# A change to a kernel

A Trainium2 kernel in raw Bass. Each change is traced through the code before it is run; then its result is given, and at the end why.

## The inputs

From the reference program:

~~~python
D_MODEL = 2048
BATCH = 1
SEQ = 256
DEPTH = 1
PLE_DIM = 256
MIX_WIDTH = D_MODEL
LRU_WIDTH = MIX_WIDTH // 2
LRU_BLOCKS = 16
LRU_BLOCK_DIM = LRU_WIDTH // LRU_BLOCKS
CONV_WIDTH = 4
LRU_C = 8.0
HEAD_DIM = 64
N_HEADS = (MIX_WIDTH - LRU_WIDTH) // HEAD_DIM
N_KV = 4
HEADS_PER_KV = N_HEADS // N_KV
KV_W = N_KV * HEAD_DIM
CMP_LEN = 32
CMP_STRIDE = 16
CMP_HIDDEN = 256
SEL_BLOCK = 64
N_SELECT = 16
N_LOCAL_FORCED = 2
WINDOW = 512
Q_BLOCK = 128
SEL_Q_CHUNK = 32
N_BUCKETS = 32
MAX_DISTANCE = 128
D_FF = 4 * D_MODEL
NORM_EPS = 1e-6
NEG_INF = -1e30
FORCE_SCORE = 1e4
IN_SIZES = (LRU_WIDTH, LRU_WIDTH, N_HEADS * HEAD_DIM, KV_W, KV_W, KV_W, KV_W, KV_W, KV_W, 3 * N_HEADS)
IN_DIM = sum(IN_SIZES)
SPLIT_POINTS = tuple(int(v) for v in np.cumsum(IN_SIZES)[:-1])
DEPTH_2 = 2
N_EVEN = (DEPTH_2 + 1) // 2
N_ODD = DEPTH_2 // 2
SB_HEADS = 8
SB_HEAD_DIM = 128
SB_WIDTH = SB_HEADS * SB_HEAD_DIM
SB_BLOCK = 128
GLA_HEADS = 8
GLA_DK = 64
GLA_DV = 128
GLA_GATE_RANK = 16
def setup_inputs(seed=0):
    out = dict(first_inputs(seed))
    for name, value in second_inputs(seed + 1).items():
        if name != "x":
            out[name + "_2"] = value
    return out
def setup_inputs(seed=0):
    import zlib
    import numpy as np
    out = dict(_drawn_inputs(seed))
    spreads = {}
    factors = {'lru_ba': 8.0,
     'lru_bx': 8.0,
     'cmp_pe_k': 4.219,
     'b_gate_2': 2.683,
     'gla_norm_gain_2': 8.0,
     's5_lambda_re_2': 8.0,
     's5_b_re_2': 2.994,
     's5_b_im_2': 3.067,
     's5_c_re_2': 2.982,
     's5_c_im_2': 3.005}
    for name, (base, spread) in spreads.items():
        noise = np.random.default_rng([zlib.crc32(name.encode()), seed]).standard_normal(out[name].shape)
        drawn = base * np.exp(spread * noise) if base else spread * noise
        out[name] = __import__('jax').numpy.asarray(drawn.astype(out[name].dtype))
    for name, factor in factors.items():
        out[name] = (out[name] * factor).astype(out[name].dtype)
    return out
~~~

## The kernel

This version passes the check below. Parts that the changes do not touch are left out, as marked.

~~~python
import numpy as np
import math
from contextlib import ExitStack
import concourse.bass as bass
from concourse import mybir
F32 = mybir.dt.float32
FR = mybir.dt.float32r
ALU = mybir.AluOpType
ACT = mybir.ActivationFunctionType
AX = mybir.AxisListType
P = 128
T = 256
D = 2048
DT = D // P
HALF = 8
EPS = 1e-6
KB = 1024
LT = 8
NH, NG, HD = 16, 4, 64
NCMP = 15
# ... lines 21 to 42 left out
    at, table = 0, {}
# ... lines 44 to 52 left out
COL, NCOL = {}, 0
# ... lines 54 to 56 left out
def build(nc, plan, x_t, stream, columns, p_t, lru_w, onehot, rel_bias, toeplitz, sb_mask, gla_masks,
          gate_up, s5_b, s5_c, out):
    PH, NPAIRS = phases(plan)
    sems = {}
    ctx = ExitStack()
    def sem(name):
        if name not in sems:
            sems[name] = ctx.enter_context(nc.semaphore(name))
        return sems[name]
    BASE = 16640
    def at(name, kib, shape, dtype=F32):
        return nc.alloc_sbuf_tensor_at(name, shape, dtype, offset=BASE + int(kib * KB))
    res = at("res", 0, [P, DT, T])
    act = at("act", 16, [P, DT, 2 * T], FR)
    w_raw = at("w_raw", 48, [P, 4, HALF * P])
    w_hi = at("w_hi", 64, [P, 4, HALF * P], FR)
    w_lo = at("w_lo", 80, [P, 4, HALF * P], FR)
    low = at("low", 96, [P, 2, T])
    ev = at("ev", 98, [P, 2, T])
    fv = at("fv", 100, [P, 2, T])
    sg = at("sg", 102, [P, 2, T])
    rms = at("rms", 104, [P, T])
    ssum = at("ssum", 105, [P, T])
    rstd = at("rstd", 106, [P, T])
    cols = at("cols", 107, [P, NCOL])
    eps_col = at("eps_col", 110.5625, [P, 1])
    lru_c = at("lru_c", 110.59375, [P, LT])
# ... lines 84 to 88 left out
    neg_upper = at("neg_upper", 112.25, [P, P])
    A = 112.75
    z = at("z", A, [P, 49, T])
    lru_x = at("lru_x", A + 38, [P, LT, T])
# ... lines 93 to 99 stand in the diff
    rel = at("rel", A + 73.5, [33, NH])
    rel_rows = at("rel_rows", A + 76, [NH, 384])
    blk = at("blk", A + 78, [P, 2, 16, NG * NCMP])
    blk_s = at("blk_s", A + 46, [P, 2, 16, 2 * NG * NCMP], FR)
    hid = at("hid", A + 62, [P, 2, 2, NG * NCMP])
    k_cmp = at("k_cmp", A + 63, [P, NG * NCMP])
    v_cmp = at("v_cmp", A + 64, [NCMP, NG * HD])
# ... lines 107 to 113 left out
    stat = at("stat", A + 50, [P, 256])
# ... lines 115 to 117 left out
    sq = at("sq", A + 54, [P, DT, T])
    pj = at("pj", A, [P, DT, T])
    act_g = at("act_g", A + 54, [P, DT, 2 * T], FR)
# ... lines 121 to 165 left out
    def col(name, n=None):
        a, b = COL[name]
        return cols[:, a:b] if n is None else cols[:, a + n:a + n + 1]
    def gain2(layer, which):
        return lambda k: col("norms2", 64 * layer + 16 * which + k)
    bank = [ctx.enter_context(nc.psum_tensor(f"bank{w}", [P, 512], F32)) for w in range(2)]
# ... lines 172 to 190 left out
    acts = [n for n in ["in1", "out1", "mlp", "gate", "in2", "out2", "ffn0", "glu", "ffn1"]
            if n in ("mlp", "ffn0", "ffn1") and n in plan
            or n in ("in1", "out1") and "mix1" in plan or n == "gate" and "ple" in plan
            or n in ("in2", "out2") and "mix2" in plan or n == "glu" and "s5" in plan]
    ACTS = {n: k for k, n in enumerate(acts)}
    adds = [n for n in ["post1", "post_mlp", "gate", "post2", "post_ffn0", "post_s5", "post_ffn1"]
            if n in NORM or n == "gate" and "ple" in plan]
    ADDS = {n: DT * (k + 1) for k, n in enumerate(adds)}
    before = {"in1": 0, "mlp": ADDS.get("post1", 0), "gate": ADDS.get("post_mlp", 0),
              "in2": ADDS.get("gate", 0), "ffn0": ADDS.get("post2", 0), "s5": ADDS.get("post_ffn0", 0),
# ... lines 201 to 207 stand in the diff
    SQUARED, n_ = {}, 0
    for name_ in order:
        if not name_.startswith("post"):
            SQUARED[name_] = n_
            n_ += 8 if name_ in ("lru", "nsa") else DT
    YSQ = {name_: k * (2 * (DT - 1) + 1) for k, name_ in enumerate(POSTS)}
# ... lines 214 to 223 left out
    hi_ready, lo_ready = sem("hi_ready"), sem("lo_ready")
    halves_used, low_copied, drained = sem("halves_used"), sem("low_copied"), sem("drained")
    act_hi, act_ready = sem("act_hi"), sem("act_ready")
    squared, y_squares, sum_spread = sem("squared"), sem("y_squares"), sem("sum_spread")
    root_taken, rstd_ready, scaled = sem("root_taken"), sem("rstd_ready"), sem("scaled")
    res_added = sem("res_added")
# ... lines 230 to 241 stand in the diff
        return lambda k: (res_added, before[name] - DT + k + 1) if before[name] else x_piece(k)
    def split_pair(i, step, evacuate, last=False):
        step(i, 3)
# ... lines 245 to 251 left out
    def run_phase(eng, name, step, evacuate, unroll=False, behind=None, alone=False, skip=0, tail=None, quiet=0, lone=None):
        a, b = PH[name]
        first = a
        a += skip
        end = b == NPAIRS
        if behind:
            if quiet:
                if a == 0:
                    split_pair(0, step, evacuate)
                    a = 1
                with eng.Fori(a, first + quiet) as i:
                    split_pair(i, step, evacuate)
                a = first + quiet
            def with_more(i, w):
                if lone and i == b - 1:
                    if w == 0:
                        lone(i)
                        behind(2 * (i - first))
                    return
                (tail if tail and i == b - 1 else evacuate)(i, w)
                behind(2 * (i - first) + w)
            for i in range(a, b):
                split_pair(i, step, with_more, alone and i == b - 1)
            return
        if unroll:
            for i in range(a, b):
                split_pair(i, step, evacuate, i == NPAIRS - 1)
            return
        if a == 0:
            split_pair(0, step, evacuate)
            a = 1
        with eng.Fori(a, b - 1 if end or tail else b) as i:
            split_pair(i, step, evacuate)
        if end or tail:
            split_pair(b - 1, step, tail or evacuate, end)
    def window(t, tile, p0, l2):
        v = t[p0:p0 + 64, tile, :].rearrange("p (n l) -> p n l", l=16)
        lo_ = v[:, 0:NCMP, l2:16:2].rearrange("p n l -> p l n")
        hi_ = v[:, 1:NCMP + 1, l2:16:2].rearrange("p n l -> p l n")
# ... lines 291 to 293 left out
        return v[:, :, size // 2:size] if second else v[:, :, 0:size // 2]
    block = ctx.enter_context(nc.Block())
    @block.sync
# ... lines 297 to 306 stand in the diff
        sp_eng.wait_ge(lo_ready, 4 * g0)
        sp_eng.wait_ge(sem("k_mm"), 1)
        sp_eng.wait_ge(sem("c_done"), 8)
        for q in range(4):
            load(g0, q)
        with sp_eng.Fori(g0 + 1, NPAIRS) as i:
            for q in range(4):
                sp_eng.wait_ge(lo_ready, 4 * i + (q - 3))
                load(i, q)
        for k in range(0, DT, 4):
            sp_eng.wait_ge(res_added, ADDS[adds[-1]] - DT + k + 4)
            sp_eng.dma_start(out.rearrange("(k p) t -> p k t", p=P)[:, k:k + 4, :], res[:, k:k + 4, :]).then_inc(sem("stored"), 16)
        sp_eng.wait_ge(sem("stored"), 64)
# ... lines 320 to 333 stand in the diff
                s.wait_ge(halves_used, 4 * i + (q - 3))
            a(w_hi[:, q, :], w_raw[:, q, :], ACT.Copy).then_inc(hi_ready, 1)
        def copy_low(i, w, n=T, src=bank):
            s.wait_ge(halves_used, 4 * i + (2 * w + 2))
            a(low[:, w, 0:n], src[w][:, n:2 * n], ACT.Copy).then_inc(low_copied, 1)
# ... lines 339 to 341 left out
        def lone_low(i):
            s.wait_ge(halves_used, 4 * i + 4)
            a(low[:, 0, :], bank[0][:, T:2 * T], ACT.Copy).then_inc(low_copied, 2)
        def norm(name, src, kt, sq_t, width, ready):
            n = NORM[name]
            for k in range(kt if ready else 0):
                s.wait_ge(*ready(k))
                a(sq_t[:, k, :], src[:, k, :], ACT.Square).then_inc(squared, 1)
            s.wait_ge(sum_spread, n + 1)
            a(rms[:, :], m[5][:, 0:T], ACT.Sqrt, bias=eps_col[:, :], scale=1.0 / width).then_inc(root_taken, 1)
        def root(name):
            s.wait_ge(sum_spread, NORM[name] + 1)
            a(rms[:, :], m[5][:, 0:T], ACT.Sqrt, bias=eps_col[:, :], scale=1.0 / D).then_inc(root_taken, 1)
        def root_table():
            a(no_use[:, :], eps_col[:, :], ACT.Sqrt)
        def enter_stage(post, pre, gain):
# ... lines 358 to 360 left out
            for k in range(DT):
                s.wait_ge(res_added, before[pre] - DT + k + 1)
                a(act[:, k, 0:T], res[:, k, :], ACT.Copy, scale=gain(k)).then_inc(act_hi, 1)
                a(y[:, k, :], res[:, k, :], ACT.Square).then_inc(squared, 1)
            hi(first + 1, 0)
            hi(first + 1, 1)
            root(pre)
            hi(first + 1, 2)
        def act_high(name, src, ready):
            for k in range(DT):
                s.wait_ge(*ready(k))
# ... lines 372 to 399 stand in the diff
                    a(lru_r[:, j, :], m[j % 2][:, 0:T], ACT.Sigmoid, bias=col("lru_ba", j)).then_inc(sem("lru_sig"), 1)
                    a(lru_i[:, j, :], m[j % 2][:, T:2 * T], ACT.Sigmoid, bias=col("lru_bx", j)).then_inc(sem("lru_sig"), 1)
                if u == 28:
                    s.wait_ge(sem("lru_vec"), 1)
                    a(lru_a[:, :, :], lru_r[:, :, :], ACT.Exp).then_inc(sem("lru_act"), 1)
                if u == 29:
# ... lines 406 to 412 stand in the diff
                    s.wait_ge(sem("lru_vec"), 3)
# ... lines 414 to 421 stand in the diff
            for lo_c, hi_c, off in ((128, 384, 127), (0, 128, 255)):
                src = bass.AP(toeplitz.tensor, off, [[383, P], [384 * P, NH], [1, hi_c - lo_c]])
                s.dma_start(bias[:, :, lo_c:hi_c], src).then_inc(sem("bias_loaded"), 16)
            s.wait_ge(sem("lru_vec"), 13)
            for kv in range(2):
                s.wait_ge(sem("blk_pe"), kv + 1)
                a(blk_s[:, kv, :, 0:60], blk[:, kv, :, :], ACT.Copy).then_inc(sem("blk_hi"), 1)
            s.wait_ge(sem("tok_mm"), 1)
            for tb in range(2):
                a(v_tok[:, tb, :, :], m[2 + tb][:, :].rearrange("p (a f) -> p a f", a=2), ACT.Copy).then_inc(sem("tok_cp"), 1)
            s.wait_ge(sem("tok_mm"), 2)
            a(g_tok[:, :, :], m[4][:, 0:96].rearrange("p (b c) -> p b c", b=2), ACT.Copy).then_inc(sem("tok_cp"), 1)
            def cmp_low(i, w):
                copy_low(i, w, 60)
                s.wait_ge(drained, 2 * i + w + 1)
                a(hid[:, i - PH["cmp"][0], w, :], ev[:, w, 0:60], ACT.Gelu_apprx_tanh).then_inc(sem("hid_ready"), 1)
            run_phase(s, "cmp", hi, cmp_low, unroll=True)
            s.wait_ge(sem("cmp_mm"), 1)
            a(k_cmp[:, :], m[0][:, 0:60], ACT.Copy).then_inc(sem("cmp_cp"), 1)
            a(v_cmp[:, :], m[1][0:NCMP, 0:256], ACT.Copy).then_inc(sem("cmp_cp"), 1)
            for k in range(8):
                a(lru_n[:, k, :], z[:, k, :], ACT.Square).then_inc(squared, 1)
            s.wait_ge(sem("cmp_vec"), 3)
            a(p_cmp[:, :, :], p_cmp[:, :, :], ACT.Exp).then_inc(sem("cmp_exp"), 1)
# ... lines 446 to 455 left out
            def att_copy(hh):
                if hh % 2 == 0:
                    s.wait_ge(sem("pct_mm"), hh // 2 + 1)
                    a(pt_cmp[:, (hh // 2) % 2, :, :], m[5][0:NCMP, :].rearrange("n (h t) -> n h t", h=2),
                      ACT.Copy).then_inc(sem("pct_cp"), 1)
# ... lines 461 to 477 left out
            norm("nsa", z[:, 8:16, :], 8, z[:, 24:32, :], LT * P, lambda k: (sem("o_cp"), 8))
# ... lines 479 to 482 left out
        def up1_low(i, w, src=bank):
# ... lines 484 to 488 left out
        def up2_low(i, w, src=bank):
# ... lines 490 to 544 left out
        if "ple" in plan:
            i0, g0 = PH["proj"][0], PH["gate"][0]
# ... lines 547 to 680 left out
        if "s5" in plan:
            norm("s5", res, DT, u5_sq, D, stream_ready("s5"))
            g0 = PH["glu"][0]
# ... lines 684 to 703 left out
            def gelu(b, n):
# ... lines 705 to 707 left out
                for i in range(4):
                    for even in range(2):
                        q0 = 64 * (i % 2) + 32 * even
                        src = (five_a, five_c)[b][2 * n + i // 2][q0:q0 + 32, 0:(k1 - k0) * width].rearrange("p (k c) -> p k c", c=width)
                        if even:
                            first, end, src = 128 * b, 128 * b + 128, src[:, :, 0:64]
                        else:
                            first, end, src = (127, 256, src) if b else (1, 126, src[:, :, 1:64])
# ... lines 716 to 763 left out
    def _(v):
        e = nc.vector
        steps = [0]
        def chain(ins):
            steps[0] += 1
            ins.then_inc(sem("dve_chain"), 1)
            v.wait_ge(sem("dve_chain"), steps[0])
        def lo(i, q):
            v.wait_ge(hi_ready, 4 * i + (q + 1))
            e.tensor_tensor(w_lo[:, q, :], w_raw[:, q, :], w_hi[:, q, :].bitcast(F32), ALU.subtract).then_inc(lo_ready, 1)
        def drain(i, w, dst, n=T, src=bank):
            v.wait_ge(low_copied, 2 * i + (w + 1))
            e.tensor_tensor(dst, src[w][:, 0:n], low[:, w, 0:n], ALU.add).then_inc(drained, 1)
        def lone_drain(i, dst):
            v.wait_ge(low_copied, 2 * i + 2)
            e.tensor_tensor(dst, bank[0][:, 0:T], low[:, 0, :], ALU.add).then_inc(drained, 2)
            v.wait_ge(drained, 2 * i + 2)
        def square_last():
            e.tensor_tensor(sq[:, DT - 1, :], y[:, DT - 1, :], y[:, DT - 1, :], ALU.mult).then_inc(last_square, 1)
        def add_residual(post, gain, low_part=None, between=None):
            n, base = NORM[post], DT * POSTS.index(post)
            v.wait_ge(root_taken, n + 1)
            e.reciprocal(rstd[:, :], rms[:, :]).then_inc(rstd_ready, 1)
            v.wait_ge(rstd_ready, n + 1)
            def scale(k):
                e.scalar_tensor_tensor(y[:, k, :], y[:, k, :], gain(k), rstd[:, :], ALU.mult, ALU.mult).then_inc(y_scaled, 1)
            scale(0)
            for k in range(DT):
# ... lines 792 to 794 left out
                e.tensor_tensor(res[:, k, :], res[:, k, :], y[:, k, :], ALU.add).then_inc(res_added, 1)
# ... lines 796 to 802 left out
        def enter_stage(post, post_gain, pre, gain):
            first = PH[FIRST[pre]][0]
            lo(first, 3)
            def low_part(k):
                v.wait_ge(act_hi, DT * ACTS[pre] + k + 1)
                e.scalar_tensor_tensor(act[:, k, T:2 * T], res[:, k, :], gain(k), act[:, k, 0:T].bitcast(F32),
                                       ALU.mult, ALU.subtract).then_inc(act_ready, 1)
# ... lines 810 to 812 left out
            v.wait_ge(root_taken, NORM[pre] + 1)
            e.reciprocal(rms[:, :], rms[:, :]).then_inc(rstd_ready, 1)
            lo(first + 1, 2)
            v.wait_ge(rstd_ready, NORM[pre] + 1)
        def norm(name, src, kt, gain, dst):
            n = NORM[name]
            v.wait_ge(root_taken, n + 1)
            e.reciprocal(rstd[:, :], rms[:, :]).then_inc(rstd_ready, 1)
            v.wait_ge(rstd_ready, n + 1)
            for k in range(kt):
                e.scalar_tensor_tensor(dst[:, k, :], src[:, k, :], gain(k), rstd[:, :],
# ... lines 824 to 832 stand in the diff
            return evacuate
        def drain_last(i, dst, add=None):
            v.wait_ge(halves_used, 4 * i + 4)
            if add is None:
                e.tensor_copy(dst, bank[1][:, T:2 * T]).then_inc(low_copied, 1)
            else:
                e.tensor_tensor(dst, add, bank[1][:, T:2 * T], ALU.add).then_inc(low_copied, 1)
            v.wait_ge(low_copied, 2 * i + 2)
            e.tensor_tensor(dst, dst, bank[1][:, 0:T], ALU.add).then_inc(drained, 1)
            v.wait_ge(drained, 2 * i + 2)
        def store_tail(i, w):
            if w == 0:
                drain(i, w, y[:, DT - 2, :])
            else:
# ... lines 847 to 874 stand in the diff
                        v.wait_ge(sem("lru_conv"), 4 * j + s_)
                        c0 = COL["conv_w"][0] + 8 * (3 - s_) + j
                        e.scalar_tensor_tensor(lru_x[:, j, s_:T], z[:, j, 0:T - s_], cols[:, c0:c0 + 1], lru_x[:, j, s_:T],
                                               ALU.mult, ALU.add).then_inc(sem("lru_conv"), 1)
                if u == 27:
                    v.wait_ge(sem("lru_sig"), 16)
# ... lines 881 to 887 stand in the diff
                                e.tensor_copy(blk[64 * l2:64 * l2 + 64, 0, 8 * part:8 * part + 8, g * NCMP:(g + 1) * NCMP],
                                              src).then_inc(sem("blk_k"), 1)
                if u == 29:
                    v.wait_ge(sem("lru_act"), 1)
                    e.tensor_tensor(z[:, 0:LT, :], lru_a[:, :, :], lru_a[:, :, :], ALU.mult).then_inc(vec, 1)
                if u == 30:
                    v.wait_ge(sem("lru_act"), 2)
                    v.wait_ge(vec, 2)
                    e.scalar_tensor_tensor(z[:, 0:LT, :], z[:, 0:LT, :], 1.0, lru_r[:, :, :], ALU.add, ALU.mult).then_inc(vec, 1)
# ... lines 897 to 907 left out
                    for k in range(4 * (u - 34), 4 * (u - 34) + 4):
                        e.tensor_tensor_scan(lru_i[:, k, :], lru_a[:, k, :], lru_x[:, k, :], 0.0, ALU.mult, ALU.add).then_inc(vec, 1)
                if u == 36:
# ... lines 911 to 917 stand in the diff
                                ALU.subtract).then_inc(sem("blk_ready"), 1)
            run_phase(v, "cmp", lo, lambda i, w: drain(i, w, ev[:, w, 0:60], 60), unroll=True)
            v.wait_ge(sem("cmp_scores"), 1)
            pc = p_cmp[:, :, :]
            for h in range(2):
                chain(e.scalar_tensor_tensor(p_cmp[:, h:32:2, :], m[h][:, 0:240].rearrange("p (j n) -> p j n", n=NCMP), HD ** -0.5,
                                             bias_cmp[:, :, :, :].rearrange("p b h n -> p (b h) n")[:, h:32:2, :],
                                             ALU.mult, ALU.add))
            e.tensor_reduce(stat[:, 0:32], pc, AX.X, ALU.max).then_inc(sem("cmp_vec"), 1)
            v.wait_ge(sem("cmp_vec"), 1)
            e.tensor_tensor(pc, pc, stat[:, 0:32].unsqueeze(2).to_broadcast([P, 32, NCMP]), ALU.subtract).then_inc(sem("cmp_vec"), 2)
# ... lines 929 to 935 left out
            e.tensor_tensor(pc, pc, stat[:, 0:32].unsqueeze(2).to_broadcast([P, 32, NCMP]), ALU.mult).then_inc(sem("cmp_p"), 1)
            v.wait_ge(sem("bias_loaded"), 32)
            n_lru = NORM["lru"] + 1
            for it in range(NH + 1):
                b, o = it % 2, (it + 1) % 2
                if it < NH:
                    if it >= 2:
                        v.wait_ge(sem("pt_mm"), 2 * it - 2)
                    for at_ in range(2):
                        v.wait_ge(sem("s_mm"), 2 * it + at_ + 1)
                        e.scalar_tensor_tensor(s_att[:, b, at_, :], m[at_][:, 0:384], HD ** -0.5, bias[:, it, :], ALU.mult, ALU.add).then_inc(sem("s_bias"), 1)
                if it:
                    v.wait_ge(sem("att_exp"), it)
                    e.reciprocal(stat[:, 112 + 8 * o:116 + 8 * o], stat[:, 96 + 8 * o:100 + 8 * o]).then_inc(sem("att_inv"), 1)
                if it < NH:
                    v.wait_ge(sem("s_bias"), 2 * it + 2)
                    e.tensor_reduce(stat[:, 80 + 8 * b:82 + 8 * b], s_att[:, b, :, 0:128], AX.X, ALU.max).then_inc(sem("att_top"), 1)
                    e.tensor_reduce(stat[:, 82 + 8 * b:84 + 8 * b], s_att[:, b, :, 128:384], AX.X, ALU.max).then_inc(sem("att_top"), 1)
# ... lines 954 to 976 left out
        def up1(i, w, src=bank):
# ... lines 978 to 981 left out
        def up2(i, w, src=bank):
# ... lines 983 to 1106 left out
        if "ple" in plan:
            i0, g0 = PH["proj"][0], PH["gate"][0]
# ... lines 1109 to 1119 left out
            def gate(i, w, src=bank):
# ... lines 1121 to 1143 left out
        if "mix2" in plan:
# ... lines 1145 to 1229 left out
            for it in range(24):
                n = 2 if it % 3 == 2 else 4
                s0 = 4 * (it % 3)
# ... lines 1233 to 1252 left out
        if "s5" in plan:
# ... lines 1254 to 1284 left out
            def scan(h, c, step):
# ... lines 1286 to 1291 left out
                if step == 0:
                    ins = e.tensor_tensor(prod[:, h, :, :, :], lam[:, h, :, :, :],
                                          prev[:, :, g].unsqueeze(1).to_broadcast([P, 2, 2, 32]), ALU.mult)
                elif step == 1:
                    ins = e.tensor_tensor(now, now, prod[:, h, 0, :, :], ALU.add)
                else:
                    ins = e.tensor_tensor(now, now, prod[:, h, 1, ::-1, :], ALU.add)
# ... lines 1299 to 1327 left out
            def glu_tail(i, w):
                if w == 0:
                    glu(i, w)
                else:
                    drain_last(i, ev[:, 1, :])
                    v.wait_ge(gate_ready, GATES["glu"] + DT)
                    e.tensor_tensor(y[:, DT - 1, :], sg[:, 0, :], ev[:, 1, :], ALU.mult).then_inc(sem("glu_y"), 1)
# ... lines 1335 to 1341 left out
    def _(g):
# ... lines 1343 to 1352 left out
        def act_low(name, src, tiles_=range(DT)):
            for k in tiles_:
                g.wait_ge(act_hi, DT * ACTS[name] + k + 1)
                e.tensor_tensor(act[:, k, T:2 * T], src(k), act[:, k, 0:T].bitcast(F32), ALU.subtract).then_inc(act_ready, 1)
        def s5_zero():
            g.wait_ge(act_ready, DT * (ACTS["ffn0"] + 1))
            e.memset(bl_dia[:, :, :, :], 0.0).then_inc(sem("b_zero"), 1)
        def square_sum(name, begin, ready):
            g.wait_ge(sum_spread, NORM[name])
            e.memset(ssum[:, :], 0.0).then_inc(y_squares, 1)
            for k in range(DT - 1):
                i, w = k // 2, k % 2
                begin(i, w)
                g.wait_ge(*ready(i, w))
# ... lines 1367 to 1376 stand in the diff
            square_sum("post1", lambda i, w: None, lambda i, w: (drained, 2 * i + (2 * PH["out1"][0] + w + 1)))
        def feed_forward(layer, name, paired):
            for (s_, gr, n, up, down, f0, y0) in GROUPS:
                if s_ != layer:
                    continue
                def f_low(tile, w):
                    g.wait_ge(f_hi, f0 + 1 + tile)
                    e.tensor_tensor(ffn[:, tile, T:2 * T], fv[:, w, :], ffn[:, tile, 0:T].bitcast(F32), ALU.subtract).then_inc(f_ready, 1)
# ... lines 1385 to 1393 left out
                def accumulate(i, w):
                    g.wait_ge(drained, 2 * i + (2 * PH[down][0] + w + 1))
                    e.tensor_tensor(y[:, 2 * i + w, :], y[:, 2 * i + w, :], ev[:, w, :], ALU.add).then_inc(y_acc, 1)
                if name == "ffn0" and gr == 2:
                    g.wait_ge(halves_used, 4 * PH[down][0])
# ... lines 1399 to 1407 left out
        if "ple" in plan:
# ... lines 1409 to 1411 left out
            for k in range(DT - 1):
                g.wait_ge(squared, SQUARED["in2"] + k + 1)
                g.wait_ge(sem("in2_sum"), k + 1)
                e.tensor_tensor(ssum[:, :], ssum[:, :], y[:, k, :], ALU.add).then_inc(sem("in2_sum"), 1)
        if "mix2" in plan:
            e.memset(one_row[:, :], 1.0).then_inc(sem("one_row"), 1)
            g.wait_ge(sem("gla_cum"), 4)
            for l in range(LEVELS):
# ... lines 1420 to 1426 left out
                e.tensor_tensor(dv[:, :, half:size], cv[:, :, half:size], mid, ALU.subtract).then_inc(sem("lv_sub"), 1)
            g.wait_ge(sem("gn_si"), 1)
            def gate(k):
# ... lines 1430 to 1445 left out
            square_sum("post2", lambda i, w: None, lambda i, w: (drained, 2 * i + (2 * PH["out2"][0] + w + 1)))
        if "ffn0" in plan:
            feed_forward("ffn0", "ffn0", True)
        if "s5" in plan:
            g.wait_ge(res_added, before["s5"])
# ... lines 1451 to 1454 left out
            act_low("glu", lambda k: y5[:, k, :])
            square_sum("post_s5", lambda i, w: None, lambda i, w: (sem("glu_y"), 2 * i + (w + 1)))
        if "ffn1" in plan:
            feed_forward("ffn1", "ffn1", True)
    @block.tensor
    def _(pe):
# ... lines 1461 to 1467 stand in the diff
            for h in range(2):
                q = 2 * w + h
                pe.wait_ge(lo_ready, 4 * i + (q + 1))
                for k in range(hk):
                    wt = slice(k * P, (k + 1) * P)
                    if tile_ready:
                        pe.wait_ge(*tile_ready(h * hk + k))
                    mm(bank[w][:, 0:2 * n], w_hi[:, q, wt], x(h * hk + k, 0, 2 * n), start=(h == 0 and k == 0), stop=False)
                for k in range(hk):
                    wt = slice(k * P, (k + 1) * P)
                    last = mm(bank[w][:, n:2 * n], w_lo[:, q, wt], x(h * hk + k, 0, n), start=False,
                              stop=(h == 1 and k == hk - 1))
                last.then_inc(halves_used, 3 if lone and h else 1)
        def first_pair(pre, act=act, squares=True):
            i = PH[FIRST[pre]][0]
            def add_square(k):
                pe.wait_ge(squared, SQUARED[pre] + k + 1)
                last = mm(m[5][:, 0:T], ones[:, :], y[:, k, :], start=(k == 0), stop=(k == DT - 1))
# ... lines 1486 to 1492 stand in the diff
                    pe.wait_ge(act_ready, DT * ACTS[pre] + k + 1)
                    for w in range(2):
                        mm(m[w][:, :], w_hi[:, 2 * w + h, wt], act[:, k, :], start=(k == 0), stop=False)
                    for w in range(2):
                        last = mm(m[w][:, T:2 * T], w_lo[:, 2 * w + h, wt], act[:, k, 0:T], start=False, stop=(k == DT - 1))
                    if k8 == HALF - 1:
                        last.then_inc(halves_used, 1 + 2 * h)
                    if k and squares:
                        add_square(k - 1)
            if squares:
                add_square(DT - 1)
# ... lines 1504 to 1530 stand in the diff
                for w in range(2):
                    if lone and i == end - 1:
                        if w == 0:
                            unit(i, w, x, kt, lone=True)
                            behind(2 * (i - start))
                    else:
                        unit(i, w, x, kt)
                        behind(2 * (i - start) + w)
        x_act = lambda k, a_, b_: act[:, k, a_:b_]
# ... lines 1540 to 1557 left out
        def norm(name, squares=None, kt=DT):
            if squares is None:
                pe.wait_ge(y_squares, YSQ[name] + 2 * (DT - 1) + 1)
                mm(m[5][:, 0:T], ones[:, :], ssum[:, :], start=True, stop=False)
                pe.wait_ge(last_square, POSTS.index(name) + 1)
                mm(m[5][:, 0:T], ones[:, :], sq[:, DT - 1, :], start=False, stop=True).then_inc(sum_spread, 1)
                return
            for k in range(kt):
                pe.wait_ge(squared, SQUARED[name] + k + 1)
                last = mm(m[5][:, 0:T], ones[:, :], squares[:, k, :], start=(k == 0), stop=(k == kt - 1))
            last.then_inc(sum_spread, 1)
# ... lines 1569 to 1588 stand in the diff
                    pe.wait_ge(sem("lru_sig"), 2 * (j - 1))
                for wx in range(2):
                    for h in range(2):
# ... lines 1592 to 1599 stand in the diff
                        last = nc.tensor.transpose(m[2 + tb][:, 256 * at_ + 128 * f:256 * at_ + 128 * f + 128],
                                                   z[:, tile + f, 128 * tb:128 * tb + 128], ident[:, :])
            last.then_inc(sem("tok_mm"), 1)
# ... lines 1603 to 1711 left out
            gemm("gate", lambda k, a_, b_: act_g[:, k, a_:b_], 16, act_tile("gate"), entered="gate")
# ... lines 1713 to 1917 left out
        at = table[name][0] * 4
# ... lines 1919 to 1940 left out
        put("gate", tiles(w["gate"]))
# ... lines 1942 to 1970 left out
def kernel(plan=PLAN, **inputs):
# ... lines 1972 to 1985 left out
    cols = np.zeros((P, NCOL), np.float32)
# ... lines 1987 to 1997 left out
    put("lru_lambda", by_tile(a["lru_lambda"][0]))
# ... lines 1999 to 2011 left out
    lru = np.stack([a["lru_wa"][0], a["lru_wx"][0]]).reshape(2, LT, 2, HD, HD).transpose(2, 3, 0, 1, 4).reshape(P, 2, LT, HD)
# ... lines 2013 to 2030 left out
    build(nc, plan, out=out, **args)
    r = run(nc, [arrays], core_ids=[0])
    return np.ascontiguousarray(r.results[0]["out"].T)[None]
~~~

## The check

Each version is built for the chip and then run in the instruction-level simulator with its race detector on. The run must end, and the outputs must be finite and agree with the reference within bounds. A version can fail by a data race, a semaphore race, a deadlock, NaN or inf, wrong values, a read of memory that it has not written, or a refusal by the build. The simulator fills memory that was never written with NaN and refuses most reads of bytes that still belong to an earlier tile.

## Change 1, to the kernel above

~~~diff
--- before.py
+++ after.py
@@ -93,7 +93,8 @@
     lru_r = at("lru_r", A + 46, [P, LT, T])
     lru_i = at("lru_i", A + 54, [P, LT, T])
     lru_a = at("lru_a", A + 62, [P, LT, T])
-    lru_wt = at("lru_wt", A + 70, [P, 2, LT, HD])
+    lru_wt = at("lru_wt", A + 86, [P, 2, LT, HD])
+    lam8 = at("lam8", A + 90, [P, 64])
     bias_cmp = at("bias_cmp", A + 74, [P, 2, NH, NCMP])
     fwd_hot = at("fwd_hot", A + 70, [33, 511])
     rev_hot = at("rev_hot", A + 72, [33, 384])
@@ -201,7 +202,7 @@
               "ffn1": ADDS.get("post_s5", 0)}
     SCALED, n_ = {}, 0
     for name_ in order:
-        if name_ in ("in1", "lru", "nsa", "s5"):
+        if name_ in ("lru", "nsa", "s5"):
             SCALED[name_] = n_
             n_ += 8 if name_ in ("lru", "nsa") else DT
     POSTS = [n for n in order if n.startswith("post")]
@@ -230,12 +231,12 @@
     f_val, f_hi, f_ready, y_acc = sem("f_val"), sem("f_hi"), sem("f_ready"), sem("y_acc")
     gate_ready = sem("gate_ready")
     y_scaled, last_square = sem("y_scaled"), sem("last_square")
-    FIRST = {"gate": "gate", "mlp": "up1_0", "ffn0": "up2_0_0", "ffn1": "up2_1_0"}
+    FIRST = {"in1": "in1", "gate": "gate", "mlp": "up1_0", "ffn0": "up2_0_0", "ffn1": "up2_1_0"}
     LAST_GROUP = {"mlp": FF1_GROUPS - 1, "ffn0": len(FF2_GROUPS) - 1, "ffn1": len(FF2_GROUPS) - 1}
     scan_step = [sem(f"scan_step{h}") for h in range(2)]
     consts, setup = sem("consts"), sem("setup")
     PRIME = 2
-    NCONST = 16 * (5 if "mix1" in plan else 2)
+    NEARLY = 32 if "mix1" in plan else 0
     def x_piece(k):
         return sem(f"x_loaded{k // 4}"), 16
     def stream_ready(name):
@@ -297,10 +298,16 @@
     def _(sp_eng):
         def load(i, q):
             sp_eng.dma_start(w_raw[:, q, :], stream[4 * i + q, :, :]).then_inc(half_loaded[q], 16)
-        for q in range(4):
+        for q in (0, 2, 1, 3):
             load(0, q)
+        sp_eng.dma_start(cols[:, 16:NCOL], columns[:, 16:NCOL]).then_inc(consts, 16)
+        sp_eng.dma_start(neg_upper[:, :], sb_mask[:, 384:512]).then_inc(consts, 16)
+        sp_eng.dma_start(lru_wt[:, :, :, :], lru_w).then_inc(sem("lru_loaded"), 16)
+        for n, q in enumerate((0, 2, 1, 3)):
+            sp_eng.wait_ge(lo_ready, n + 1)
+            load(1, q)
         g0 = PH["glu"][0]
-        with sp_eng.Fori(1, g0) as i:
+        with sp_eng.Fori(2, g0) as i:
             for q in range(4):
                 sp_eng.wait_ge(lo_ready, 4 * i + (q - 3))
                 load(i, q)
@@ -320,14 +327,14 @@
     @block.scalar
     def _(s):
         a = nc.scalar.activation
+        if "mix1" in plan:
+            s.dma_start(fwd_hot[:, :], onehot[:, 0:511]).then_inc(sem("hots"), 16)
+            s.dma_start(rel[0:32, :], rel_bias).then_inc(sem("hots"), 16)
+        s.dma_start(cols[:, 0:16], columns[:, 0:16]).then_inc(sem("first_gain"), 16)
         for k in range(0, DT, 4):
             s.dma_start(res[:, k:k + 4, :], x_t.rearrange("(k p) t -> p k t", p=P)[:, k:k + 4, :]).then_inc(x_piece(k)[0], 16)
-        s.dma_start(cols[:, :], columns).then_inc(consts, 16)
-        s.dma_start(neg_upper[:, :], sb_mask[:, 384:512]).then_inc(consts, 16)
         if "mix1" in plan:
-            s.dma_start(fwd_hot[:, :], onehot[:, 0:511]).then_inc(consts, 16)
-            s.dma_start(rev_hot[:, :], onehot[:, 511:895]).then_inc(consts, 16)
-            s.dma_start(rel[0:32, :], rel_bias).then_inc(consts, 16)
+            s.dma_start(rev_hot[:, :], onehot[:, 511:895]).then_inc(sem("rev_hot"), 16)
         def hi(i, q):
             s.wait_ge(half_loaded[q], 16 * (i + 1))
             if not (isinstance(i, int) and i == 0):
@@ -372,28 +379,44 @@
                 a(act[:, k, 0:T], src[:, k, :], ACT.Copy).then_inc(act_hi, 1)
         def scaled_ready(name, first=0):
             return lambda k: (scaled, SCALED[name] + k + 1)
-        for q in range(3):
-            hi(0, q)
         s.wait_ge(setup, 5)
-        s.wait_ge(consts, NCONST)
+        root_table()
+        hi(0, 0)
+        hi(0, 2)
         if "mix1" in plan:
+            s.wait_ge(sem("first_gain"), 16)
+            for k in range(DT):
+                if k == 4:
+                    hi(0, 1)
+                if k == 6:
+                    hi(0, 3)
+                s.wait_ge(*x_piece(k))
+                a(act[:, k, 0:T], res[:, k, :], ACT.Copy, scale=col("norm_mix_pre", k)).then_inc(act_hi, 1)
+                a(y[:, k, :], res[:, k, :], ACT.Square).then_inc(squared, 1)
+            hi(1, 0)
+            hi(1, 1)
+            root("in1")
+            hi(1, 2)
+            for w in range(2):
+                copy_low(0, w, src=m)
             s.wait_ge(sem("setup_mm"), 1)
-            a(rel_rows[:, :], m[0][0:NH, 0:384], ACT.Copy).then_inc(sem("setup_cp"), 1)
-            a(bias_cmp[:, :, :, :].rearrange("p b h n -> p b n h"),
-              m[1][:, 0:480].rearrange("p (b n h) -> p b n h", b=2, n=NCMP), ACT.Copy).then_inc(sem("setup_cp"), 1)
-            s.wait_ge(sem("setup_cp"), 2)
+            a(rel_rows[:, :], m[2][0:NH, 0:384], ACT.Copy).then_inc(sem("setup_cp"), 1)
+            for b in range(2):
+                j0 = 8 * NH * (1 - b)
+                a(bias_cmp[:, b, :, :].rearrange("p h n -> p n h"),
+                  m[3][:, j0:j0 + NCMP * NH].rearrange("p (n h) -> p n h", n=NCMP), ACT.Copy).then_inc(sem("setup_cp"), 1)
+            s.wait_ge(sem("setup_cp"), 1)
             s.dma_start(toeplitz, rel_rows[:, :].unsqueeze(1).to_broadcast([NH, P, 384])).then_inc(sem("toep_out"), 16)
-            s.dma_start(lru_wt[:, :, :, :], lru_w).then_inc(sem("lru_loaded"), 16)
-            s.wait_ge(sem("lam_neg"), 1)
-            a(stat[:, 24:32], stat[:, 8:16], ACT.Exp).then_inc(sem("lam_exp"), 1)
-            norm("in1", res, DT, sq, D, stream_ready("in1"))
-            act_high("in1", sq, scaled_ready("in1"))
+            s.wait_ge(drained, 2)
             def value_blocks(g):
                 for l2 in range(2):
                     for part, src in enumerate(window(z, 26 + g // 2, 64 * (g % 2), l2)):
                         a(blk[64 * l2:64 * l2 + 64, 1, 8 * part:8 * part + 8, g * NCMP:(g + 1) * NCMP],
                           src, ACT.Copy).then_inc(sem("blk_v"), 1)
             def lru_behind(u):
+                if u == 17:
+                    s.wait_ge(sem("lam_neg"), 1)
+                    a(lam8[:, 24:32], lam8[:, 8:16], ACT.Exp).then_inc(sem("lam_exp"), 1)
                 j = u - 19
                 if 0 <= j < LT:
                     s.wait_ge(sem("lru_mm"), j + 1)
@@ -406,7 +429,7 @@
                     s.wait_ge(sem("lru_act"), 1)
                     a(lru_r[:, :, :], lru_r[:, :, :], ACT.Tanh, scale=-1.0).then_inc(sem("lru_act"), 1)
                 if u in (30, 31):
-                    s.wait_ge(drained, 28)
+                    s.wait_ge(sem("in1_z"), 28)
                     value_blocks(2 * (u - 30))
                     value_blocks(2 * (u - 30) + 1)
                 if u == 32:
@@ -414,8 +437,8 @@
                     a(lru_r[:, :, :], z[:, 0:LT, :], ACT.Sqrt).then_inc(sem("lru_act"), 1)
                 if u == 33:
                     a(z[:, LT:2 * LT, :], z[:, LT:2 * LT, :], ACT.Gelu_apprx_tanh).then_inc(sem("lru_act"), 1)
-            run_phase(s, "in1", hi, copy_low, behind=lru_behind, quiet=LT, lone=lone_low)
-            s.wait_ge(drained, 37)
+            run_phase(s, "in1", hi, copy_low, behind=lru_behind, skip=1, quiet=LT, lone=lone_low)
+            s.wait_ge(sem("in1_z"), 37)
             a(z[0:48, 36, :], z[0:48, 36, :], ACT.Sigmoid).then_inc(sem("gate_sig"), 1)
             s.wait_ge(halves_used, 4 * PH["in1"][1])
             s.wait_ge(sem("toep_out"), 16)
@@ -824,9 +847,12 @@
                                        ALU.mult, ALU.mult).then_inc(scaled, 1)
         e.memset(rel[32:33, :], NEG).then_inc(setup, 1)
         v.wait_ge(setup, 5)
-        v.wait_ge(consts, NCONST)
-        for q in range(3):
-            lo(0, q)
+        def first_lo(n):
+            q = (0, 2, 1, 3)[n]
+            v.wait_ge(hi_ready, n + 1)
+            e.tensor_tensor(w_lo[:, q, :], w_raw[:, q, :], w_hi[:, q, :].bitcast(F32), ALU.subtract).then_inc(lo_ready, 1)
+        for n in range(2):
+            first_lo(n)
         def store(name, dst, first=0):
             def evacuate(i, w):
                 drain(i, w, dst[:, 2 * (i - PH[name][0]) + w, :])
@@ -847,28 +873,59 @@
                 drain_last(i, y[:, DT - 1, :])
                 square_last()
         if "mix1" in plan:
-            c8 = lambda n: stat[:, 8 * n:8 * n + 8]
-            chain(e.tensor_scalar(c8(0), col("lru_lambda"), -1.0, None, ALU.mult))
-            chain(e.tensor_tensor(c8(1), c8(0), col("lru_lambda"), ALU.min))
-            e.tensor_scalar(c8(2), c8(0), 0.0, None, ALU.max).then_inc(sem("lam_neg"), 1)
-            v.wait_ge(sem("lam_exp"), 1)
-            chain(e.tensor_scalar(c8(4), c8(3), 2.0, None, ALU.add))
-            chain(e.reciprocal(c8(5), c8(4)))
-            chain(e.tensor_tensor(c8(4), c8(3), c8(5), ALU.mult))
-            chain(e.tensor_tensor(c8(5), c8(4), c8(4), ALU.mult))
-            chain(e.tensor_scalar(c8(6), c8(5), 1.0 / 17, 1.0 / 15, ALU.mult, ALU.add))
-            for k in (13, 11, 9, 7, 5, 3, 1):
-                chain(e.tensor_tensor(c8(6), c8(6), c8(5), ALU.mult))
-                chain(e.tensor_scalar(c8(6), c8(6), 1.0 / k, None, ALU.add))
-            chain(e.tensor_tensor(c8(6), c8(6), c8(4), ALU.mult))
-            chain(e.scalar_tensor_tensor(c8(6), c8(6), 2.0, c8(2), ALU.mult, ALU.add))
-            chain(e.tensor_scalar(lru_c[:, :], c8(6), -8.0, None, ALU.mult))
-            norm("in1", res, DT, lambda k: col("norm_mix_pre", k), sq)
+            v.wait_ge(sem("first_gain"), 16)
+            for k in range(DT):
+                if k in (5, 7):
+                    first_lo((k - 1) // 2)
+                v.wait_ge(act_hi, k + 1)
+                e.scalar_tensor_tensor(act[:, k, T:2 * T], res[:, k, :], col("norm_mix_pre", k), act[:, k, 0:T].bitcast(F32),
+                                       ALU.mult, ALU.subtract).then_inc(act_ready, 1)
+            lo(1, 0)
+            lo(1, 1)
+            v.wait_ge(root_taken, 1)
+            e.reciprocal(rms[:, :], rms[:, :]).then_inc(rstd_ready, 1)
+            lo(1, 2)
+            v.wait_ge(rstd_ready, 1)
+            def scaled_in1(i, w, src=bank):
+                drain(i, w, ev[:, w, :], src=src)
+                v.wait_ge(drained, 2 * i + (w + 1))
+                e.tensor_tensor(z[:, 2 * i + w, :], ev[:, w, :], rms[:, :], ALU.mult).then_inc(sem("in1_z"), 1)
+            def lone_in1(i):
+                lone_drain(i, ev[:, 0, :])
+                e.tensor_tensor(z[:, 36, :], ev[:, 0, :], rms[:, :], ALU.mult).then_inc(sem("in1_z"), 1)
+            for w in range(2):
+                scaled_in1(0, w, m)
+            c8 = lambda n: lam8[:, 8 * n:8 * n + 8]
+            def decay(part):
+                if part == 0:
+                    v.wait_ge(consts, NEARLY)
+                    chain(e.tensor_scalar(c8(0), col("lru_lambda"), -1.0, None, ALU.mult))
+                    chain(e.tensor_tensor(c8(1), c8(0), col("lru_lambda"), ALU.min))
+                    e.tensor_scalar(c8(2), c8(0), 0.0, None, ALU.max).then_inc(sem("lam_neg"), 1)
+                if part == 1:
+                    v.wait_ge(sem("lam_exp"), 1)
+                    chain(e.tensor_scalar(c8(4), c8(3), 2.0, None, ALU.add))
+                    chain(e.reciprocal(c8(5), c8(4)))
+                    chain(e.tensor_tensor(c8(4), c8(3), c8(5), ALU.mult))
+                    chain(e.tensor_tensor(c8(5), c8(4), c8(4), ALU.mult))
+                    chain(e.tensor_scalar(c8(6), c8(5), 1.0 / 17, 1.0 / 15, ALU.mult, ALU.add))
+                if part in (2, 3):
+                    for k in ((13, 11, 9, 7), (5, 3, 1))[part - 2]:
+                        chain(e.tensor_tensor(c8(6), c8(6), c8(5), ALU.mult))
+                        chain(e.tensor_scalar(c8(6), c8(6), 1.0 / k, None, ALU.add))
+                if part == 3:
+                    chain(e.tensor_tensor(c8(6), c8(6), c8(4), ALU.mult))
+                    chain(e.scalar_tensor_tensor(c8(6), c8(6), 2.0, c8(2), ALU.mult, ALU.add))
+                    chain(e.tensor_scalar(lru_c[:, :], c8(6), -8.0, None, ALU.mult))
             vec = sem("lru_vec")
             def lru_behind(u):
+                if u == 16:
+                    decay(0)
+                if 24 <= u < 27:
+                    decay(u - 23)
                 j = u - 16
                 if 0 <= j < LT:
-                    v.wait_ge(drained, j + 1)
+                    v.wait_ge(sem("in1_z"), j + 1)
                     e.tensor_scalar(lru_x[:, j, :], z[:, j, :], cols[:, COL["conv_w"][0] + 24 + j:COL["conv_w"][0] + 25 + j],
                                     col("conv_b", j), ALU.mult, ALU.add).then_inc(sem("lru_conv"), 1)
                     for s_ in (1, 2, 3):
@@ -881,7 +938,7 @@
                     e.tensor_tensor(lru_r[:, :, :], lru_r[:, :, :], lru_c[:, :].unsqueeze(2).to_broadcast([P, LT, T]),
                                     ALU.mult).then_inc(vec, 1)
                 if u == 28:
-                    v.wait_ge(drained, 26)
+                    v.wait_ge(sem("in1_z"), 26)
                     for g in range(NG):
                         for l2 in range(2):
                             for part, src in enumerate(window(z, 24 + g // 2, 64 * (g % 2), l2)):
@@ -911,7 +968,7 @@
                     v.wait_ge(sem("lru_act"), 4)
                     v.wait_ge(vec, 12)
                     e.tensor_tensor(z[:, 0:LT, :], lru_i[:, :, :], z[:, LT:2 * LT, :], ALU.mult).then_inc(vec, 1)
-            run_phase(v, "in1", lo, store("in1", z), behind=lru_behind, quiet=LT, lone=lambda i: lone_drain(i, z[:, 36, :]))
+            run_phase(v, "in1", lo, scaled_in1, behind=lru_behind, skip=1, quiet=LT, lone=lone_in1)
             for kv in range(2):
                 v.wait_ge(sem("blk_hi"), kv + 1)
                 e.tensor_tensor(blk_s[:, kv, :, 60:120], blk[:, kv, :, :], blk_s[:, kv, :, 0:60].bitcast(F32),
@@ -1367,10 +1424,7 @@
                 e.tensor_tensor(sq[:, k, :], y[:, k, :], y[:, k, :], ALU.mult).then_inc(y_squares, 1)
                 g.wait_ge(y_squares, YSQ[name] + 2 * k + 2)
                 e.tensor_tensor(ssum[:, :], ssum[:, :], sq[:, k, :], ALU.add).then_inc(y_squares, 1)
-        for k in range(0, DT, 4):
-            g.wait_ge(*x_piece(k))
         if "mix1" in plan:
-            act_low("in1", lambda k: sq[:, k, :])
             g.wait_ge(sem("lru_sig"), 16)
             e.tensor_tensor(lru_x[:, :, :], lru_x[:, :, :], lru_i[:, :, :], ALU.mult).then_inc(sem("lru_ix"), 1)
             act_low("out1", lambda k: lru_n[:, k, :] if k < 8 else z[:, 16 + k, :])
@@ -1461,7 +1515,8 @@
         mm = nc.tensor.matmul
         def unit(i, w, x, kt, n=T, tile_ready=None, two_back=False, lone=False):
             if two_back:
-                pe.wait_ge(drained, 2 * (i - 1) + (w - 1))
+                if i > 1:
+                    pe.wait_ge(drained, 2 * (i - 1) + (w - 1))
             elif not (isinstance(i, int) and i == 0):
                 pe.wait_ge(drained, 2 * i + (w - 1))
             hk = kt // 2
@@ -1486,7 +1541,7 @@
                 if k == DT - 1:
                     last.then_inc(sum_spread, 1)
             for h in range(2):
-                pe.wait_ge(lo_ready, 4 * i + 3 + h)
+                pe.wait_ge(lo_ready, 4 * i + (2 + 2 * h if pre == "in1" else 3 + h))
                 for k8 in range(HALF):
                     k = HALF * h + k8
                     wt = slice(k8 * P, k8 * P + P)
@@ -1504,27 +1559,23 @@
         def gemm(name, x, kt, tile_ready, behind=None, entered=None, after_first=None, quiet=None, lone=False):
             start, end = PH[name]
             if entered:
-                if entered == "gate":
-                    first_pair(entered, act_g, False)
-                else:
-                    first_pair(entered)
+                first_pair(entered, act_g if entered == "gate" else act, entered != "gate")
                 for w in range(2):
                     unit(start + 1, w, x, kt, two_back=True)
-                with pe.Fori(start + 2, end) as i:
-                    for w in range(2):
-                        unit(i, w, x, kt)
-                return
-            unit(start, 0, x, kt, tile_ready=tile_ready)
-            if after_first:
-                after_first()
-            if behind and not quiet:
-                behind(0)
-            unit(start, 1, x, kt)
-            if behind and not quiet:
-                behind(1)
-            looped = end if not behind else start + (quiet or 1)
-            if looped > start + 1:
-                with pe.Fori(start + 1, looped) as i:
+                begin = start + 2
+            else:
+                unit(start, 0, x, kt, tile_ready=tile_ready)
+                if after_first:
+                    after_first()
+                if behind and not quiet:
+                    behind(0)
+                unit(start, 1, x, kt)
+                if behind and not quiet:
+                    behind(1)
+                begin = start + 1
+            looped = end if not behind else start + quiet if quiet else begin
+            if looped > begin:
+                with pe.Fori(begin, looped) as i:
                     for w in range(2):
                         unit(i, w, x, kt)
             for i in range(looped, end):
@@ -1569,20 +1620,19 @@
         def act_tile(name):
             return lambda k: (act_ready, DT * ACTS[name] + k + 1)
         pe.wait_ge(setup, 5)
-        pe.wait_ge(consts, NCONST)
         if "mix1" in plan:
-            mm(m[0][0:NH, 0:384], rel[:, :], rev_hot[:, :], start=True, stop=True)
-            for b in range(2):
-                for n in range(NCMP):
-                    s0 = 224 + 128 * b - 16 * n
-                    last = mm(m[1][:, (b * NCMP + n) * NH:(b * NCMP + n + 1) * NH], fwd_hot[:, s0:s0 + 128], rel[:, :], start=True, stop=True)
-            last.then_inc(sem("setup_mm"), 1)
-            norm("in1", sq)
+            pe.wait_ge(sem("hots"), 32)
+            for n in range(NCMP + 8):
+                s0 = 352 - 16 * n
+                mm(m[3][:, n * NH:(n + 1) * NH], fwd_hot[:, s0:s0 + 128], rel[:, :], start=True, stop=True)
+            pe.wait_ge(sem("rev_hot"), 16)
+            mm(m[2][0:NH, 0:384], rel[:, :], rev_hot[:, :], start=True, stop=True).then_inc(sem("setup_mm"), 1)
             def lru_gates(u):
                 j = u - 18
                 if not 0 <= j < LT:
                     return
                 if j == 0:
+                    pe.wait_ge(consts, NEARLY)
                     pe.wait_ge(sem("lru_loaded"), 16)
                 pe.wait_ge(sem("lru_conv"), 4 * j + 4)
                 if j >= 2:
@@ -1592,8 +1642,8 @@
                         pr = slice(64 * h, 64 * h + 64)
                         last = mm(m[j % 2][pr, wx * T:(wx + 1) * T], lru_wt[pr, wx, j, :], lru_x[pr, j, :], start=True, stop=True)
                 last.then_inc(sem("lru_mm"), 1)
-            gemm("in1", x_act, 16, act_tile("in1"), behind=lru_gates, quiet=LT, lone=True)
-            pe.wait_ge(drained, 2 * PH["in1"][1])
+            gemm("in1", x_act, 16, act_tile("in1"), behind=lru_gates, entered="in1", quiet=LT, lone=True)
+            pe.wait_ge(sem("in1_z"), 37)
             for tb in range(2):
                 for at_, tile in enumerate((30, 34)):
                     for f in range(2):
~~~

### Trace

1. The diff in order.
   - `lru_wt` moves from A+70 to A+86, and `lam8` is new at A+90.
   - "in1" leaves `SCALED` and enters `FIRST`. `NCONST` becomes `NEARLY` = 32.
   - Sync loads pair 0 as q = 0, 2, 1, 3, then `cols` 16 onward, `neg_upper` and `lru_wt`, then pair 1 in the same order. Its loop starts at 2.
   - Scalar gets `first_gain`, `hots` and `rev_hot`, a fused first stage, `copy_low(0, w, src=m)`, setup copies from m[2] and m[3], and an exp at u = 17.
   - Vector gets `first_lo`, the low parts of `act`, `rms` inverted in place, `scaled_in1` with `in1_z`, and `decay`.
   - Gpsimd loses its x waits and `act_low("in1")`.
   - PE gets the `i > 1` guard, a `lo_ready` target of 2+2h, a merged `gemm`, and new setup matmuls.

2. Space. `lru_wt` is 2·8·64·4 = 4096 B, A+86 to A+90. `lam8` takes 256 B. A+90 is 202.75 KiB, or 207616 B; with BASE 16640 and 256 the end is 224512 B, under 229376 B (224 KiB). Among printed neighbours, `act_g` ends exactly at A+86 and `blk` (7680 B) at A+85.5, so neither touches it. The place of `y` is left out.

3. Do weight loads and splits agree for pair 0? Scalar issues hi(0,0), hi(0,2), hi(0,1) at k=4, hi(0,3) at k=6. `first_lo(n)` waits `hi_ready, n + 1` with q = (0,2,1,3)[n], the same order. Sync waits `lo_ready, n + 1` before `load(1, q)` in that order, so each reload follows the last read of its `w_raw` quarter. In `Fori(2, g0)`, i=2, q=0 waits for 5, which is lo(1,0). Each `half_loaded[q]` has one DMA in flight at a time. The orders match.

4. PE first pair: h=0 reads quarters 0 and 2 and waits for lo_ready 2; h=1 reads 1 and 3 and waits for 4. `halves_used` gains 1, then 3. hi(1,0) needs 1, and by then quarter 0 is used; hi(1,1) needs 2, met only at 4; hi(1,2) needs 3, also met at 4. lo(1,0) waits hi_ready 5, so `w_lo` is safe as well.

5. Can this start hang? PE h=0 needs act_ready 8. Vector reaches k=7 after `first_lo(2)` at k=5 (hi_ready 3) and `first_lo(3)` at k=7 (hi_ready 4), both produced by scalar before its k=7 copy. PE's squares need `squared` 16 and then raise sum_spread to 1, which `root("in1")` awaits. Vector waits root_taken 1, then lo(1,2) needs hi_ready 7, which scalar issues right after root. `scaled_in1(0, w, m)` needs low_copied 1 and 2. Scalar's later wait `drained, 2` needs nothing after itself. PE's setup matmuls need only DMAs and `setup`. No cycle.

6. PSUM. The first pair uses m[0], m[1], m[5]; setup uses m[2], m[3]. copy_low(0,w) waits for 2 or 4, both met only at 4, after PE leaves m[0] and m[1]. Vector reads m[0] after scalar's copy of it, while scalar reads m[1]: different banks. unit(1,w) writes `bank[w]` for the first time, so skipping the wait at i=1 is harmless. i=2, w=0 waits drained 3, which includes tile (1,0). lru_gates next writes m[0] at u=18, behind lru_conv 4 and much later drained values.

7. Is `low` overwritten early? unit(1,0) does not wait for pair 0's drain, so copy_low(1,0) could have met drain(0,0) still reading. `s.wait_ge(drained, 2)` stands before run_phase and closes this.

8. Setup bias. Old starts were 224+128b−16n; new ones 352−16n', n' = 0..22. For b=1, n'=n and j0=0; for b=0, n'=n+8 and j0=128. Columns reach 368 of 512, and s0 goes from 352 down to 0. Every matmul has start=True and none accumulates, so clearing the bank's bits is harmless.

9. `setup_cp` now has three increments, while scalar waits for 1. All come from ScalarE, and the Trainium skill's TensorE page calls its queue strict FIFO; `rel_rows` is copied first, so count 1 belongs to it and the toeplitz DMA reads finished rows. `bias_cmp` is read by vector only after `cmp_scores`, well past scalar's later increments. Tok transposes reuse m[2] and m[3] behind in1_z 37, which needs later scalar copies.

10. Phase loops. skip=1, quiet=8 gives Fori(1,8), then 8..18, on scalar and vector. PE runs the first pair, unit 1, Fori(2,8), then 8..18. The first unrolled u is 16 everywhere. `split_pair` is mostly left out; the prologue hi or lo (1,0), (1,1), (1,2) has the shape of `enter_stage`.

11. `in1_z`: pairs 0..17 give 36, lone gives 37. Vector's wait at u=28 for 26 is behind its own 29. Scalar's 28 covers tiles 26 and 27; scalar's sigmoid on tile 36 and PE wait for 37. `drained` still totals 38. `ev` is written, awaited through `drained, 2 * i + (w + 1)`, then multiplied; its rewrite one pair later is a write after a read on the same engine, and vector's wait on `drained` for the tile in between stands before it.

12. `rms` stays inverted for all of in1. Scalar's next root write comes after its wait for in1_z 37. The in-place reciprocal is awaited by rstd_ready 1. The row scale is per token and constant over the contraction, so applying it after the matmul gives the same product.

13. `decay`. u=16 waits consts 32 (two DMAs, full count), writes c8(0..2) and raises lam_neg; scalar at u=17 exponentiates lam8[8:16] into 24:32; u=24 waits lam_exp. c8(2) has no chain wait, but lam_exp depends on lam_neg from that write. `lru_c` finishes at u=26 before its use at u=27. The vector needs nothing of scalar's u=17 before lam_neg, so no loop of waits. `lam8` also keeps c8 away from `stat` at A+50, whose bytes `lru_r` writes from u=19.

14. Constants. `col("norm_mix_pre", k)` must lie in columns 0:16; the `COL` lines are left out. Later columns on scalar (lru_ba) follow lru_mm, behind lru_conv and consts. Gpsimd's removed x waits guarded reads that left with `act_low`; vector reads of `res` follow act_hi, behind x_piece. act_ready gets its 16 from vector, the same count as before.

15. Weighing. No printed line leads to a fault. The riskiest new access is copy_low(1,0) overwriting `low` while pair 0 is drained, closed by `s.wait_ge(drained, 2)`. What remains is the unseen place of `y` and the column order. The forecast is a pass.

Verdict before the run: it passes the check (chance of passing: 86 in 100).

### Result

The version passed the check. It also gave the right result on a Trainium2 chip.

## Why change 1 passed

A near version failed with a data race:

~~~text
RaceCondition: Single-core race (core 0)
WRITE(w_raw_51) without proper synchronization with prior op READ(w_raw_51) which is Activation instruction #20, but this WRITE is only synchronized with Activation instructions through #11. The current op is SDMA packets on HWDGE queue of SP (qSPDynamicHW) engines 0,1,2,3,4,5,6,7,8,9,10,11,12,13,14,15 (#8 on engine 0).
Prior Instruction I-306 : ACT Activation wait:S[half_loaded1]>=16 out=[dt.float32r@w_hi_52_set+1024:[[4096, 128], [1, 1024]]] in=[dt.float32@w_raw_51_set+1024:[[4096, 128], [1, 1024]], 0, 1, 0] func=ActivationFunctionType.Copy  update:S[hi_ready]++1
[cut]
~~~

From that version to this one:

~~~diff
--- before.py
+++ after.py
@@ -304,6 +304,9 @@
         sp_eng.dma_start(neg_upper[:, :], sb_mask[:, 384:512]).then_inc(consts, 16)
         sp_eng.dma_start(lru_wt[:, :, :, :], lru_w).then_inc(sem("lru_loaded"), 16)
+        for n, q in enumerate((0, 2, 1, 3)):
+            sp_eng.wait_ge(lo_ready, n + 1)
+            load(1, q)
         g0 = PH["glu"][0]
-        with sp_eng.Fori(1, g0) as i:
+        with sp_eng.Fori(2, g0) as i:
             for q in range(4):
                 sp_eng.wait_ge(lo_ready, 4 * i + (q - 3))
@@ -405,4 +408,5 @@
             s.wait_ge(sem("setup_cp"), 1)
             s.dma_start(toeplitz, rel_rows[:, :].unsqueeze(1).to_broadcast([NH, P, 384])).then_inc(sem("toep_out"), 16)
+            s.wait_ge(drained, 2)
             def value_blocks(g):
                 for l2 in range(2):
~~~

Pair 0 is split in the order 0, 2, 1, 3: scalar runs `hi(0, 0)`, `hi(0, 2)`, then `hi(0, 1)` at k = 4 and `hi(0, 3)` at k = 6, and `first_lo` follows that order. So `lo_ready` = 2 means that quarters 0 and 2 are finished, not 0 and 1.

The near version reloaded pair 1 in `Fori(1, g0)`, with `sp_eng.wait_ge(lo_ready, 4 * i + (q - 3))`. For i = 1, q = 1 that waits for 2, and `load(1, 1)` may then write `w_raw` quarter 1 before the copy of `hi(0, 1)` has read it. The message names that copy: it waits on `half_loaded1` and has offset 1024 in `w_raw` and `w_hi`, which is quarter 1. The write is a transfer on the SP queue.

This version peels pair 1: `for n, q in enumerate((0, 2, 1, 3))` with `sp_eng.wait_ge(lo_ready, n + 1)`. Quarter 1 now waits for 3, which `first_lo(2)` raises after reading that quarter, itself behind `hi_ready` 3. From pair 2 the natural order holds again. The deciding rule is in the code: a count stands for a quarter only if, in the producer's order, that quarter is finished by that count. The message confirms it.

The diff also adds `s.wait_ge(drained, 2)`, which the message does not concern; a version lacking only that wait was not run.

The trace in hindsight. The forecast was right. Step 3 decided it: it matched `n + 1` with (0, 2, 1, 3) on both sides, the place where the near version raced. Step 15 ranked the `low` overwrite of step 7 as riskier; the shown failure was in `w_raw`. Two statements in steps 13 and 14 are false. Step 14 says that Gpsimd's removed x waits "guarded reads that left with `act_low`", but the removed `act_low("in1", lambda k: sq[:, k, :])` read `sq` and `act` behind `act_hi`, not the loaded `res`. The other is in step 13: "whose bytes `lru_r` writes from u=19". `lru_r` starts at A+46 with 1 KiB per tile, so `stat` at A+50 is reached by tile j = 4, at u = 23. Steps 10 and 14 leaned on left-out lines: the rest of `split_pair`, `COL`; steps 2 and 15 left the place of `y` open. The pass settles those doubts for the simulator, and the stated correct chip result agrees.

To carry over. When a producer starts to handle the slots of a shared buffer in a new order while one counter stands for all of them, check each waiter's count against the slot it reuses, including the first trip of a loop that keeps the old order.
